# Layer-1 weight prefetch, shared task queue and TensorE modulation products across the layer boundary

A Trainium2 kernel in Tile, reviewed for correctness before it was run.

## The reference

~~~python
import jax, jax.numpy as jnp
from jax import lax
import numpy as np
D_MODEL = 1024
BATCH = 1
SEQ = 256
DEPTH = 2
HEAD_DIM = 64
D_MIX = D_MODEL
RET_HEADS = 4
GMLP_GROUPS = 4
NSA_HEADS = 8
NSA_KV_HEADS = 2
NSA_GROUP = NSA_HEADS // NSA_KV_HEADS
RET_WIDTH = RET_HEADS * HEAD_DIM
GMLP_WIDTH = GMLP_GROUPS * HEAD_DIM
NSA_WIDTH = NSA_HEADS * HEAD_DIM
KV_WIDTH = NSA_KV_HEADS * HEAD_DIM
N_BRANCH = 3
RET_CHUNK = 128
GMLP_CHUNK = 128
CMP_LEN = 32
CMP_STRIDE = 16
CMP_HIDDEN = 128
SEL_BLOCK = 64
SEL_TOPK = 8
WINDOW = 512
NSA_Q_BLOCK = 64
ROPE_THETA = 10000.0
N_EXPERTS = 16
N_EXPERT_GROUPS = 4
EXPERTS_PER_GROUP = N_EXPERTS // N_EXPERT_GROUPS
EXPERT_TOPK = 2
D_EXPERT = 512
NORM_EPS = 1e-6
NEG_INF = -1e30
FORCE_SCORE = 1e4
IN_SPLITS = (RET_WIDTH, RET_WIDTH, RET_WIDTH, RET_WIDTH, GMLP_WIDTH, GMLP_WIDTH, NSA_WIDTH,
             KV_WIDTH, KV_WIDTH, KV_WIDTH, KV_WIDTH, KV_WIDTH, KV_WIDTH, NSA_HEADS * N_BRANCH)
N_IN = sum(IN_SPLITS)
kernel_name = "hybrid_retention_gmlp_nsa_grouped_moe"
def rms_norm(x, g):
    xf = x.astype(jnp.float32)
    y = xf * lax.rsqrt(jnp.mean(xf * xf, axis=-1, keepdims=True) + NORM_EPS)
    return (y * g.astype(jnp.float32)).astype(x.dtype)
def layer_norm(x, g):
    xf = x.astype(jnp.float32)
    mu = jnp.mean(xf, axis=-1, keepdims=True)
    var = jnp.mean(jnp.square(xf - mu), axis=-1, keepdims=True)
    return ((xf - mu) * lax.rsqrt(var + NORM_EPS) * g.astype(jnp.float32)).astype(x.dtype)
def rope(x, pos):
    half = x.shape[-1] // 2
    inv_freq = jnp.power(ROPE_THETA, -jnp.arange(half, dtype=jnp.float32) / half)
    ang = pos.astype(jnp.float32)[..., None] * inv_freq
    cos = jnp.cos(ang)[:, :, None, :]
    sin = jnp.sin(ang)[:, :, None, :]
    xf = x.astype(jnp.float32)
    x1, x2 = xf[..., :half], xf[..., half:]
    return jnp.concatenate([x1 * cos - x2 * sin, x1 * sin + x2 * cos], axis=-1).astype(x.dtype)
def retention(q, k, v, g, pos, norm_g):
    B, S, H, d = q.shape
    C = RET_CHUNK
    nC = S // C
    dt = q.dtype
    q = rope(q, pos)
    k = rope(k, pos) * (d ** -0.5)
    log_gamma = jnp.log1p(-jnp.power(2.0, -5.0 - jnp.arange(H, dtype=jnp.float32)))
    idx = jnp.arange(C, dtype=jnp.float32)
    diff = idx[:, None] - idx[None, :]
    decay_in = jnp.where(diff >= 0, jnp.exp(jnp.maximum(diff, 0.0)[None] * log_gamma[:, None, None]), 0.0).astype(dt)
    decay_q = jnp.exp((idx + 1.0)[:, None] * log_gamma[None]).astype(dt)
    decay_k = jnp.exp((C - 1.0 - idx)[:, None] * log_gamma[None]).astype(dt)
    decay_chunk = jnp.exp(C * log_gamma).astype(dt)
    qc = q.reshape(B, nC, C, H, d).swapaxes(0, 1)
    kc = k.reshape(B, nC, C, H, d).swapaxes(0, 1)
    vc = v.reshape(B, nC, C, H, d).swapaxes(0, 1)
    def step(state, qkv):
        qb, kb, vb = qkv
        inner = jnp.einsum('bnhd,bmhd->bhnm', qb, kb) * decay_in
        o = jnp.einsum('bhnm,bmhe->bnhe', inner, vb)
        o = o + jnp.einsum('bnhd,bhde->bnhe', qb, state) * decay_q[None, :, :, None]
        state = state * decay_chunk[None, :, None, None] + jnp.einsum('bmhd,bmhe->bhde', kb * decay_k[None, :, :, None], vb)
        return state, o
    state0 = jnp.zeros((B, H, d, d), dt)
    _, o = lax.scan(step, state0, (qc, kc, vc))
    o = rms_norm(o.swapaxes(0, 1).reshape(B, S, H, d), norm_g)
    return o.reshape(B, S, H * d) * jax.nn.silu(g)
def chunked_spatial_gating(u, v, ln_g, w_s, b_s):
    B, S, _ = u.shape
    nC = S // GMLP_CHUNK
    u = jax.nn.gelu(u)
    v = layer_norm(jax.nn.gelu(v), ln_g)
    vc = v.reshape(B, nC, GMLP_CHUNK, GMLP_GROUPS, HEAD_DIM)
    causal = jnp.tril(jnp.ones((GMLP_CHUNK, GMLP_CHUNK), dtype=bool))
    w = jnp.where(causal[None], w_s, 0.0)
    s = jnp.einsum('gts,bnsgc->bntgc', w, vc) + b_s.T[None, None, :, :, None]
    return u * s.reshape(B, S, GMLP_WIDTH)
def compress_blocks(kv, pe, w1, w2):
    B, S, G, d = kv.shape
    chunks = kv.reshape(B, S // CMP_STRIDE, CMP_STRIDE, G, d)
    blocks = jnp.concatenate([chunks[:, :-1], chunks[:, 1:]], axis=2)
    h = jax.nn.gelu(jnp.einsum('bnlgd,ldh->bngh', blocks + pe[None, None, :, None, :], w1))
    return jnp.einsum('bngh,hd->bngd', h, w2)
def masked_softmax(s, mask):
    p = jax.nn.softmax(jnp.where(mask, s.astype(jnp.float32), NEG_INF), axis=-1)
    return p * mask
def native_sparse_attention(q, kc_raw, vc_raw, ks, vs, kw, vw, gate_logits, pos,
                            q_norm_g, k_norm_g, pe_k, pe_v, w1_k, w2_k, w1_v, w2_v):
    B, S, H, d = q.shape
    G, R = NSA_KV_HEADS, NSA_GROUP
    dt = q.dtype
    scale = d ** -0.5
    q = rope(rms_norm(q, q_norm_g), pos)
    kc = compress_blocks(kc_raw, pe_k, w1_k, w2_k)
    vc = compress_blocks(vc_raw, pe_v, w1_v, w2_v)
    kc = rope(rms_norm(kc, k_norm_g[0]), pos[:, CMP_LEN - 1::CMP_STRIDE])
    ks = rope(rms_norm(ks, k_norm_g[1]), pos)
    kw = rope(rms_norm(kw, k_norm_g[2]), pos)
    n_cmp = kc.shape[1]
    n_sel = S // SEL_BLOCK
    top_n = min(SEL_TOPK, n_sel)
    cmp_start = jnp.arange(n_cmp) * CMP_STRIDE
    cmp_end = cmp_start + CMP_LEN - 1
    sel_start = jnp.arange(n_sel) * SEL_BLOCK
    overlap = ((cmp_start[:, None] < sel_start[None] + SEL_BLOCK) & (cmp_start[:, None] + CMP_LEN > sel_start[None])).astype(jnp.float32)
    ks_blk = ks.reshape(B, n_sel, SEL_BLOCK, G, d).transpose(0, 3, 1, 2, 4)
    vs_blk = vs.reshape(B, n_sel, SEL_BLOCK, G, d).transpose(0, 3, 1, 2, 4)
    kw_pad = jnp.pad(kw, ((0, 0), (WINDOW, 0), (0, 0), (0, 0)))
    vw_pad = jnp.pad(vw, ((0, 0), (WINDOW, 0), (0, 0), (0, 0)))
    gates = jax.nn.sigmoid(gate_logits.reshape(B, S, G, R, N_BRANCH))
    n_blk = S // NSA_Q_BLOCK
    q_blocks = q.reshape(B, n_blk, NSA_Q_BLOCK, G, R, d).swapaxes(0, 1)
    g_blocks = gates.reshape(B, n_blk, NSA_Q_BLOCK, G, R, N_BRANCH).swapaxes(0, 1)
    b_ix = jnp.arange(B)[:, None, None, None]
    g_ix = jnp.arange(G)[None, :, None, None]
    sel_off = jnp.arange(SEL_BLOCK)
    win_off = jnp.arange(NSA_Q_BLOCK + WINDOW) - WINDOW
    j = jnp.arange(n_sel)
    def block(args):
        i, qb, gb = args
        t = i * NSA_Q_BLOCK + jnp.arange(NSA_Q_BLOCK)
        s_c = jnp.einsum('bqgrd,bngd->bgrqn', qb, kc) * scale
        p_c = masked_softmax(s_c, cmp_end[None, :] <= t[:, None])
        o_c = jnp.einsum('bgrqn,bngd->bqgrd', p_c.astype(dt), vc)
        imp = jnp.einsum('bgrqn,nj->bgqj', p_c, overlap)
        cur = t // SEL_BLOCK
        forced = (j[None] == 0) | (j[None] == cur[:, None]) | (j[None] == cur[:, None] - 1)
        allowed = sel_start[None] <= t[:, None]
        score = jnp.where(forced, FORCE_SCORE, jnp.where(allowed, imp, -1.0))
        _, idx = lax.top_k(score, top_n)
        k_g = ks_blk[b_ix, g_ix, idx]
        v_g = vs_blk[b_ix, g_ix, idx]
        tok = idx[..., None] * SEL_BLOCK + sel_off
        m_s = (tok <= t[None, None, :, None, None]).reshape(B, G, 1, NSA_Q_BLOCK, top_n * SEL_BLOCK)
        s_s = jnp.einsum('bqgrd,bgqkld->bgrqkl', qb, k_g).reshape(B, G, R, NSA_Q_BLOCK, top_n * SEL_BLOCK) * scale
        p_s = masked_softmax(s_s, m_s).reshape(B, G, R, NSA_Q_BLOCK, top_n, SEL_BLOCK)
        o_s = jnp.einsum('bgrqkl,bgqkld->bqgrd', p_s.astype(dt), v_g)
        start = i * NSA_Q_BLOCK
        k_w = lax.dynamic_slice_in_dim(kw_pad, start, NSA_Q_BLOCK + WINDOW, axis=1)
        v_w = lax.dynamic_slice_in_dim(vw_pad, start, NSA_Q_BLOCK + WINDOW, axis=1)
        spos = start + win_off
        m_w = (spos[None] <= t[:, None]) & (t[:, None] - spos[None] < WINDOW) & (spos[None] >= 0)
        s_w = jnp.einsum('bqgrd,bsgd->bgrqs', qb, k_w) * scale
        p_w = masked_softmax(s_w, m_w)
        o_w = jnp.einsum('bgrqs,bsgd->bqgrd', p_w.astype(dt), v_w)
        return gb[..., 0:1] * o_c + gb[..., 1:2] * o_s + gb[..., 2:3] * o_w
    out = lax.map(block, (jnp.arange(n_blk), q_blocks, g_blocks))
    return out.swapaxes(0, 1).reshape(B, S, H * d)
def grouped_moe(h, router_w, router_b, w_gate, w_up, w_down):
    B, S, D = h.shape
    probs = jax.nn.softmax((h @ router_w).astype(jnp.float32), axis=-1)
    sel = (probs + router_b.astype(jnp.float32)).reshape(B, S, N_EXPERT_GROUPS, EXPERTS_PER_GROUP)
    group_score = jnp.sum(lax.top_k(sel, EXPERT_TOPK)[0], axis=-1)
    best_group = jnp.argmax(group_score, axis=-1)
    in_group = (best_group[..., None] == jnp.arange(N_EXPERT_GROUPS))[..., None]
    sel = jnp.where(in_group, sel, NEG_INF).reshape(B, S, N_EXPERTS)
    _, top_idx = lax.top_k(sel, EXPERT_TOPK)
    top_w = jnp.take_along_axis(probs, top_idx, axis=-1)
    top_w = top_w / jnp.sum(top_w, axis=-1, keepdims=True)
    gates = jnp.einsum('bske,bsk->bse', jax.nn.one_hot(top_idx, N_EXPERTS, dtype=jnp.float32), top_w).astype(h.dtype)
    out = jnp.zeros_like(h)
    for e in range(N_EXPERTS):
        a = jax.nn.silu(h @ w_gate[e]) * (h @ w_up[e])
        out = out + (gates[..., e:e + 1] * a) @ w_down[e]
    return out
def setup_inputs(seed: int = 0) -> dict:
    key = jax.random.key(seed)
    ks = jax.random.split(key, 32)
    f32 = jnp.float32
    nrm = lambda k, shape, s: jax.random.normal(k, shape, f32) * s
    L = DEPTH
    return {
        "x": nrm(ks[0], (BATCH, SEQ, D_MODEL), 1.0),
        "c": nrm(ks[1], (BATCH, D_MODEL), 1.0),
        "positions": (jnp.arange(SEQ, dtype=jnp.int32)[None, :] + jax.random.randint(ks[2], (BATCH, 1), 0, 1024, dtype=jnp.int32)),
        "ada_w": nrm(ks[3], (L, D_MODEL, 6 * D_MODEL), 0.5 * D_MODEL ** -0.5),
        "ada_b": nrm(ks[4], (L, 6 * D_MODEL), 0.02),
        "norm_mix_g": 1.0 + nrm(ks[5], (L, D_MODEL), 0.05),
        "norm_ffn_g": 1.0 + nrm(ks[6], (L, D_MODEL), 0.05),
        "w_in": nrm(ks[7], (L, D_MODEL, N_IN), D_MODEL ** -0.5),
        "w_out": nrm(ks[8], (L, D_MIX, D_MODEL), D_MIX ** -0.5),
        "ret_norm_g": 1.0 + nrm(ks[9], (L, RET_HEADS, HEAD_DIM), 0.05),
        "gmlp_ln_g": 1.0 + nrm(ks[10], (L, GMLP_WIDTH), 0.05),
        "gmlp_ws": nrm(ks[11], (L, GMLP_GROUPS, GMLP_CHUNK, GMLP_CHUNK), GMLP_CHUNK ** -0.5),
        "gmlp_b": 1.0 + nrm(ks[12], (L, GMLP_GROUPS, GMLP_CHUNK), 0.05),
        "nsa_q_norm_g": 1.0 + nrm(ks[13], (L, HEAD_DIM), 0.05),
        "nsa_k_norm_g": 1.0 + nrm(ks[14], (L, N_BRANCH, HEAD_DIM), 0.05),
        "cmp_pe_k": nrm(ks[15], (L, CMP_LEN, HEAD_DIM), 0.1),
        "cmp_pe_v": nrm(ks[16], (L, CMP_LEN, HEAD_DIM), 0.1),
        "cmp_w1_k": nrm(ks[17], (L, CMP_LEN, HEAD_DIM, CMP_HIDDEN), (CMP_LEN * HEAD_DIM) ** -0.5),
        "cmp_w2_k": nrm(ks[18], (L, CMP_HIDDEN, HEAD_DIM), CMP_HIDDEN ** -0.5),
        "cmp_w1_v": nrm(ks[19], (L, CMP_LEN, HEAD_DIM, CMP_HIDDEN), (CMP_LEN * HEAD_DIM) ** -0.5),
        "cmp_w2_v": nrm(ks[20], (L, CMP_HIDDEN, HEAD_DIM), CMP_HIDDEN ** -0.5),
        "router_w": nrm(ks[21], (D_MODEL, N_EXPERTS), D_MODEL ** -0.5),
        "router_b": nrm(ks[22], (N_EXPERTS,), 0.01),
        "moe_w_gate": nrm(ks[23], (L, N_EXPERTS, D_MODEL, D_EXPERT), D_MODEL ** -0.5),
        "moe_w_up": nrm(ks[24], (L, N_EXPERTS, D_MODEL, D_EXPERT), D_MODEL ** -0.5),
        "moe_w_down": nrm(ks[25], (L, N_EXPERTS, D_EXPERT, D_MODEL), D_EXPERT ** -0.5),
    }
def reference(x, c, positions, ada_w, ada_b, norm_mix_g, norm_ffn_g, w_in, w_out,
              ret_norm_g, gmlp_ln_g, gmlp_ws, gmlp_b, nsa_q_norm_g, nsa_k_norm_g,
              cmp_pe_k, cmp_pe_v, cmp_w1_k, cmp_w2_k, cmp_w1_v, cmp_w2_v,
              router_w, router_b, moe_w_gate, moe_w_up, moe_w_down):
    B, S, _ = x.shape
    offsets = [int(o) for o in np.cumsum(IN_SPLITS)[:-1]]
    for l in range(DEPTH):
        mod = jax.nn.silu(c) @ ada_w[l] + ada_b[l]
        sh1, sc1, g1, sh2, sc2, g2 = [m[:, None, :] for m in jnp.split(mod, 6, axis=-1)]
        h = rms_norm(x, norm_mix_g[l]) * (1.0 + sc1) + sh1
        z = h @ w_in[l]
        rq, rk, rv, rg, gu, gv, nq, kc, vc, kse, vse, kwi, vwi, gl = jnp.split(z, offsets, axis=-1)
        head = lambda a, n: a.reshape(B, S, n, HEAD_DIM)
        y_ret = retention(head(rq, RET_HEADS), head(rk, RET_HEADS), head(rv, RET_HEADS), rg, positions, ret_norm_g[l])
        y_gmlp = chunked_spatial_gating(gu, gv, gmlp_ln_g[l], gmlp_ws[l], gmlp_b[l])
        y_nsa = native_sparse_attention(
            head(nq, NSA_HEADS), head(kc, NSA_KV_HEADS), head(vc, NSA_KV_HEADS),
            head(kse, NSA_KV_HEADS), head(vse, NSA_KV_HEADS), head(kwi, NSA_KV_HEADS), head(vwi, NSA_KV_HEADS),
            gl, positions, nsa_q_norm_g[l], nsa_k_norm_g[l],
            cmp_pe_k[l], cmp_pe_v[l], cmp_w1_k[l], cmp_w2_k[l], cmp_w1_v[l], cmp_w2_v[l])
        y = jnp.concatenate([y_ret, y_gmlp, y_nsa], axis=-1) @ w_out[l]
        x = x + g1 * y
        h2 = rms_norm(x, norm_ffn_g[l]) * (1.0 + sc2) + sh2
        x = x + g2 * grouped_moe(h2, router_w, router_b, moe_w_gate[l], moe_w_up[l], moe_w_down[l])
    return x
_drawn_inputs = setup_inputs
def setup_inputs(seed=0):
    import zlib
    import numpy as np
    out = dict(_drawn_inputs(seed))
    spreads = {}
    factors = {'gmlp_ln_g': 2.721,
     'nsa_q_norm_g': 3.568,
     'nsa_k_norm_g': 8.0,
     'cmp_pe_k': 3.745,
     'ret_norm_g': 3.321,
     'cmp_pe_v': 2.71,
     'gmlp_b': 3.292}
    for name, (base, spread) in spreads.items():
        noise = np.random.default_rng([zlib.crc32(name.encode()), seed]).standard_normal(out[name].shape)
        drawn = base * np.exp(spread * noise) if base else spread * noise
        out[name] = __import__('jax').numpy.asarray(drawn.astype(out[name].dtype))
    for name, factor in factors.items():
        out[name] = (out[name] * factor).astype(out[name].dtype)
    return out
~~~

## The kernel before

This version passed the check below.

Parts that the change does not touch are left out, as marked.

~~~python
import contextlib
import numpy as np
import concourse.bass as bass
import concourse.tile as tile
from concourse import mybir
from concourse.masks import make_identity
F32 = mybir.dt.float32
F32R = mybir.dt.float32r
BF16 = mybir.dt.bfloat16
I32 = mybir.dt.int32
AF = mybir.ActivationFunctionType
OP = mybir.AluOpType
AX = mybir.AxisListType
PSUM = bass.MemoryType.PSUM
L = 2
S = 256
NE = 16
CAP = 64
RING = 11
RES = 13
ND = 4
CAB = (((0, 2, 15), (0, 0, 16)), ((2, 4, 4), (0, 2, 8), (2, 4, 15), (0, 0, 16)))
TB = 1
PEV = ((3,), ())
LK = 2
F1 = True
F2 = False
ENG4 = (mybir.EngineType.PE, mybir.EngineType.Activation, mybir.EngineType.DVE, mybir.EngineType.SP)
NOVF = 7
OVE = 8
CAB0 = (0, 0)
OFL = LFL = True
GROUPS = (1, 0, 2, 3)
EORD = (0, 1, 2, 3)
WARM = (1, 6)
WV = (0, 1, 5)
NPA = ("0011", "0011")
S4P = ("00000000", "01111111")
WP = (3, 3)
TASKV = ((2, 3, 4, 5), (2, 3, 4, 5))
XRA = ((1, 1), (1, 0))
XSV = ((1, 1), (1, 0))
ADB = "D"
LAG = (0, 0, 1, 3)
FIRST = "a0 00 a1 10 a2 20 a3 a4 01 a5 11 a6 21 a7"
RETJ = (0, 1)
EPS = 1e-6
OVF = True
NEG = -1e30
GK = 2.0 * float(np.sqrt(2.0 / np.pi))
TWO_PI = 2.0 * float(np.pi)
C1 = 6.28125
C2 = 0.0019350051879882812
C3 = TWO_PI - C1 - C2
ORDER = ["s3 cmp s5 a01.0 a01.1 a01.2 a01.3 s4 a02.0 a02.1 o1 o0 a02.2 a02.3 a10.0 a10.1 a10.2 a10.3".split(),
         "s0 s1 s2 cmp s3 a11.0 a11.1 s5 a11.2 a11.3 s4 a12.0 a12.1 o1 o0 a12.2 a12.3".split()]
FILL = [["00000000", "00000000", "10101010", "10100000", "00", "21212121", "2222000000000000", 0],
        ["01010101", "01010101", "00000000", "00101010", "00", "10101010", "2222000000000000", 0, "000000000000000000000000"]]
SM = {}
_o = 0
for _n, _w in (("adab", 48), ("gmix", 8), ("gffn", 8), ("pe", 32), ("retg", 2), ("lng", 2),
               ("qkg", 4), ("w2", 128), ("cT", 8)):
    SM[_n] = (_o, _w)
    _o += _w
SMW = _o
def trunk(tc, I, out):
    nc = tc.nc
    P = 128
    V, A, G, T, Y = nc.vector, nc.scalar, nc.gpsimd, nc.tensor, nc.sync
    import contextlib
    ctx = contextlib.ExitStack()
    with ctx:
        cp = ctx.enter_context(tc.tile_pool(name="cp", bufs=1))
        ring = ctx.enter_context(tc.tile_pool(name="ring", bufs=RING))
        ps = ctx.enter_context(tc.tile_pool(name="ps", bufs=8, space=PSUM))
        up = ctx.enter_context(tc.tile_pool(name="up", bufs=1))
        NB = {"b8": 2, "c6": 2, "f4": 3, "t2": 7, "k1": 7, "wh": 5}
        def tl(cls, shape, name, dt=F32):
            return up.tile([P] + shape, dt, tag=cls, name=name, bufs=NB[cls])
        def sml(shape, name, dt=F32, bufs=1):
            return up.tile([P] + shape, dt, tag="s_" + name, name=name, bufs=bufs)
        def bank(tag="W", name="pw"):
            return ps.tile([P, 512], F32, tag=tag if ND else "b", name=name, bufs=(ND if tag == "D" else 8 - ND))
        def slot(src, name="slot"):
            n = src.shape[-1]
            t = ring.tile([P, 2048], F32, tag="slot", name=name)
            Y.dma_start(t[:, :n], src)
            return t
        def slots(src, name="slot"):
            n = src.shape[-1] // 2
            return [slot(src[:, n * i:n * i + n], name) for i in range(2)]
        sm = [cp.tile([P, SMW], F32, name=f"sm{l}") for l in range(L)]
        xT = cp.tile([P, 8, S], F32, name="xT")
# ... lines 94 to 96 left out
        ident = cp.tile([P, P], F32, name="ident")
        make_identity(nc, ident)
        epsc = cp.tile([P, 3], F32, name="epsc")
        G.memset(epsc[:, 0:1], EPS)
        G.memset(epsc[:, 1:2], 64.0 * EPS)
        G.memset(epsc[:, 2:3], 1.0)
        onesd = cp.tile([P, P], F32, name="onesd")
        G.memset(onesd, 1.0 / 1024)
        def sigm(out, x, scale=-1.0):
            A.activation(out, x, AF.Exp, scale=scale)
            A.activation(out, out, AF.Ln, bias=epsc[:, 2:3])
            A.activation(out, out, AF.Exp, scale=-1.0)
        def gelu(out, x, shape):
# ... lines 110 to 122 left out
        fr = cp.tile([P, 2], F32, name="fr")
# ... lines 124 to 126 left out
        sb_ = cp.tile([P, 1024], F32, name="sb_")
        sigm(sb_, cb_)
        V.tensor_tensor(sb_, sb_, cb_, op=OP.mult)
        sT = cp.tile([P, 8], F32, name="sT")
        scol = cp.tile([P, 8, 32], F32, name="scol")
        sel2 = cp.tile([P, 2], F32, name="sel2")
# ... lines 133 to 137 left out
        cosT = cp.tile([P, S], F32, name="cosT")
        sinT = cp.tile([P, S], F32, name="sinT")
        ang = tl("k1", [S], "ang")
        V.tensor_copy(ang, pi)
        V.tensor_scalar(ang, ang, fr[:, 0:1], None, op0=OP.mult)
        kf = tl("k1", [S], "kf")
        V.tensor_scalar(kf, ang, 1.0 / TWO_PI, 12582912.0, op0=OP.mult, op1=OP.add)
        V.tensor_scalar(kf, kf, -12582912.0, None, op0=OP.add)
        for cst in (C1, C2, C3):
            V.scalar_tensor_tensor(ang, kf, -cst, ang, op0=OP.mult, op1=OP.add)
        V.tensor_scalar(ang, ang, 3.1415925, -3.1415925, op0=OP.min, op1=OP.max)
        def angles(after):
            with tc.issue_after(after):
                A.activation(sinT, ang, AF.Sin, scale=fr[:, 1:2])
                sin_ = A.activation(cosT, ang, AF.Sin, scale=0.5)
            V.tensor_tensor(cosT, cosT, cosT, op=OP.mult)
            V.tensor_scalar(cosT, cosT, -2.0, 1.0, op0=OP.mult, op1=OP.add)
            with tc.issue_after(sin_.ins):
                return exp_ln_tables()
        mods = [cp.tile([P, 48], F32, name=f"mod{l}") for l in range(L)]
        def load_ada(l, q, s):
            return slots(I["adaw"][l, q, s], "adaslot")
        def ada_half(l, q, k, w):
            d = slice(16 * q + 2 * k, 16 * q + 2 * k + 2)
            mv_, ab_ = mods[l][:, d], smv(l, "adab")[:, d]
            for b in range(2):
                wb = w[:, 1024 * b:1024 * b + 1024]
                V.scalar_tensor_tensor(wb, wb, 1.0, sb_, op0=OP.mult, op1=OP.mult, accum_out=mv_[:, b:b + 1])
            V.tensor_tensor(mv_, mv_, ab_, op=OP.add)
        def ada_tasks(l, v, ws):
            ws = [w for p_ in ws for w in p_]
            if v not in PEV[l]:
                return [lambda k=k: ada_half(l, v // 2, 4 * (v % 2) + k, ws[k]) for k in range(4)]
            st = []
            tag = "W" if v in WV else "D"
            def step(k):
                if k == 0:
                    st.append(bank(tag, "pad"))
                for kk in range(2):
                    for hf in range(2):
                        j = 32 * (2 * kk + hf)
                        T.matmul(st[0][j:j + 32, :], scol[:, 2 * k + kk, :], ws[k][:, 1024 * kk + 512 * hf:1024 * kk + 512 * hf + 512],
                                 start=k == 0, stop=k == 3, skip_group_check=True)
                if k == 3:
                    pc = tl("t2", [512], "pc")
                    A.copy(pc, st[0])
                    pt = bank(tag, "pad2")
                    for i in range(4):
                        T.matmul(pt[:, 2 * i:2 * i + 2], pc[:, P * i:P * i + P], sel2, start=True, stop=True)
                    V.tensor_tensor(mod(l, v).rearrange("p (h i) -> p h i", h=2), pt[:, :8].rearrange("p (i h) -> p h i", h=2),
                                    smv(l, "adab")[:, 8 * v:8 * v + 8].rearrange("p (h i) -> p h i", h=2), op=OP.add)
            return [lambda k=k: step(k) for k in range(4)]
        def mod(l, v):
            return mods[l][:, v:16:2] if l == 0 and v < 2 else mods[l][:, 8 * v:8 * v + 8]
        def load_s(l, i):
            return slots(I["win4"][l] if i == 5 else I["win"][l, i], "winslot")
        def half(src, i):
            n = src.shape[-1] // 2
            return [slot(src[:, n * i:n * i + n])]
        a00, ld0 = [], {}
        for w in FIRST.split():
            if w[0] == "a":
                a00 += half(I["adaw"][0, 0, int(w[1]) // 2], int(w[1]) % 2)
            else:
                ld0.setdefault("s" + w[0], []).extend(half(I["win"][0, int(w[0])], int(w[1])))
        bo = cp.tile([P, 2, P], F32, name="bo")
        G.memset(bo, 0.0)
# ... lines 205 to 207 left out
        perm = cp.tile([P, P], F32, name="perm")
# ... lines 209 to 212 left out
        dup = cp.tile([P, 2, P], F32, name="dup")
# ... lines 214 to 216 left out
        identb = cp.tile([P, P], BF16, name="identb")
        V.tensor_copy(identb, ident)
        tri = tl("t2", [2, P], "tri")
        G.memset(tri, 0.0)
        G.affine_select(out=tri, in_=tri, compare_op=OP.is_ge, fill=NEG, base=0,
                        pattern=[[0, 2], [-1, P]], channel_multiplier=1)
        trib = cp.tile([P, 2, P], BF16, name="trib")
        V.tensor_copy(trib, tri)
        ub = cp.tile([P, P], BF16, name="ub")
        G.memset(ub, 0.0)
        G.affine_select(out=ub, in_=ub, compare_op=OP.is_ge, fill=1.0, base=0,
                        pattern=[[-1, P]], channel_multiplier=1)
        oneb = cp.tile([P, P], BF16, name="oneb")
        G.memset(oneb, 1.0)
        zb = cp.tile([P, P], BF16, name="zb")
        G.memset(zb, 0.0)
        cm01 = cp.tile([P, 2, 16], F32, name="cm01")
        G.memset(cm01, 1.0)
        G.affine_select(out=cm01, in_=cm01, compare_op=OP.is_ge, fill=0.0, base=-31,
                        pattern=[[128, 2], [-16, 16]], channel_multiplier=1)
        cmneg = cp.tile([P, 2, 16], F32, name="cmneg")
        G.memset(cmneg, 0.0)
        G.affine_select(out=cmneg, in_=cmneg, compare_op=OP.is_ge, fill=NEG, base=-31,
                        pattern=[[128, 2], [-16, 16]], channel_multiplier=1)
        hm = cp.tile([P, 4, 2], F32, name="hm")
        G.memset(hm, 1.0)
        G.affine_select(out=hm, in_=hm, compare_op=OP.is_ge, fill=0.0, base=0,
                        pattern=[[-16, 4], [-64, 2]], channel_multiplier=1)
        G.affine_select(out=hm, in_=hm, compare_op=OP.is_ge, fill=0.0, base=15,
                        pattern=[[16, 4], [64, 2]], channel_multiplier=-1)
        iot = cp.tile([P, 2, CAP], F32, name="iot")
        G.iota(iot, pattern=[[0, 2], [1, CAP]], base=1, channel_multiplier=0, allow_small_or_imprecise_dtypes=True)
        csel = cp.tile([P, 2, 2, 16], F32, name="csel")
# ... lines 250 to 256 left out
        kcr = cp.tile([P, 2, 16], F32, name="kcr")
        G.memset(kcr, 0.0)
        W4 = cp.tile([P, 8, 16], F32, name="W4")
        G.memset(W4, 0.0)
        cu = cp.tile([P, 2, 24], F32, name="cu")
        G.memset(cu, 0.0)
        dec = cp.tile([P, 4, 256], F32, name="dec")
        rw = cp.tile([P, 8, 16], F32, name="rw")
        rb = cp.tile([P, 16], F32, name="rb")
        sel4 = cp.tile([P, 16], F32, name="sel4")
# ... lines 267 to 269 left out
        def tables(after):
            with tc.issue_after(after):
                exp_ln_tables()
        def rms_r(l, src, last=None):
            pm = bank("W", "pm")
            for c in range(8):
                sq = tl("k1", [S], "sq")
                sq_ = A.activation(sq, src[:, c, :], AF.Square)
                T.matmul(pm[:, :S], onesd, sq, start=c == 0, stop=c == 7)
            if last is not None:
                last(sq_.ins)
            r = tl("k1", [S], "r")
            A.activation(r, pm[:, :S], AF.Ln, bias=epsc[:, 0:1])
            A.activation(r, r, AF.Exp, scale=-0.5)
            return r
        def rms(l, gname, vs, vc, src):
# ... lines 286 to 293 left out
            return h
        wc, fl = [0], [0]
        def whl(wv, n):
            hl = tl("wh", [2, 512], "whl", F32R)
            hi, lo = hl[:, 0, :n], hl[:, 1, :n]
            with contextlib.ExitStack() as st:
                for i_ in fence[1:]:
                    st.enter_context(tc.issue_after(i_))
                A.copy(hi, wv)
                wc[0] += 1
                (G if wc[0] % WP[fl[0]] == 0 else V).tensor_tensor(lo, wv, hi.bitcast(F32), op=OP.subtract)
            return hi, lo
        def mm3(o, a, b, start, stop):
            T.matmul(o, a[0], b[0], start=start, stop=False, skip_group_check=True)
            T.matmul(o, a[0], b[1], start=False, stop=False, skip_group_check=True)
            T.matmul(o, a[1], b[0], start=False, stop=stop, skip_group_check=True)
        def rope_norm(pool, xs, sq, n, nt, gcol, pg, cos, sin, outs, sumidx, eps):
            pr = bank("W", "pr")
            prv = pr[:, :n * nt].rearrange("p (t n) -> p t n", t=nt)
            T.matmul(pr[:, :n * nt], pg, xs, start=True, stop=True)
            pm = bank("W", "pm2")
            pmv = pm[:, :n * nt].rearrange("p (t n) -> p t n", t=nt)
            T.matmul(pm[:, :n * nt], bo[:, sumidx, :], sq, start=True, stop=True)
            r = tl("t2", [nt, n], "rnr")
            A.activation(r, pmv, AF.Ln, bias=eps)
            A.activation(r, r, AF.Exp, scale=-0.5)
            a = tl("t2", [nt, n], "rna")
            b = tl("t2", [nt, n], "rnb")
            cb = cos.unsqueeze(1).to_broadcast([P, nt, n])
            sb = sin.unsqueeze(1).to_broadcast([P, nt, n])
            V.scalar_tensor_tensor(a, xs, gcol, cb, op0=OP.mult, op1=OP.mult)
            V.tensor_tensor(b, prv, sb, op=OP.mult)
            V.tensor_tensor(a, a, b, op=OP.add)
            V.tensor_tensor(outs, a, r, op=OP.mult)
        fence = []
        for l in range(L):
            yy_ = []
            with contextlib.nullcontext():
                for nm in ("yhi", "ylo"):
                    t = ring.tile([P, 8, S], F32R, tag="slot", name=nm)
                    V.tensor_copy(t[:, 0, 0:1], epsc[:, 0:1])
                    yy_.append(t)
            yhi, ylo = yy_
            ld = dict(ld0) if l == 0 else {}
            fl[0] = l
            for n in ORDER[l]:
                if n[0] == "s":
                    ld[n] = load_s(l, int(n[1]))
                elif n == "cmp":
                    ld[n] = slots(I["cmpw"][l], "cmpslot")
                elif n[0] == "o":
                    ld[n] = slots(I["wout"][l, int(n[1])], "woslot")
                else:
                    ld[n] = load_ada(int(n[1]), int(n[2]), int(n[4]))
            tasks = []
            for v in TASKV[l]:
                tasks += ada_tasks(l, v, [ld[f"a{l}{v // 2}.{2 * (v % 2) + i}"] for i in range(2)])
            if l == 0:
                for v in (0, 1):
                    tasks += ada_tasks(1, v, [ld[f"a10.{2 * v + i}"] for i in range(2)])
            def fill(n):
                for _ in range(int(n)):
                    if tasks:
                        tasks.pop(0)()
            if True:
                pp = up
                r = rms_r(l, xT, angles if l == 0 else tables)
                hhi = tl("b8", [8, S], "hhi", F32R)
                hlo = tl("b8", [8, S], "hlo", F32R)
                gs = sml([8], "gs", bufs=2)
                if l:
                    V.scalar_tensor_tensor(gs, mod(l, 1), 1.0, smv(l, "gmix"), op0=OP.add, op1=OP.mult)
                def hchunk(c):
                    if l == 0:
                        ada_half(0, 0, c, a00[c])
                        V.scalar_tensor_tensor(gs[:, c:c + 1], mods[l][:, 2 * c + 1:2 * c + 2], 1.0, smv(l, "gmix")[:, c:c + 1],
                                               op0=OP.add, op1=OP.mult)
                    sh = mod(l, 0)[:, c:c + 1]
                    t = tl("k1", [S], "ht")
                    V.scalar_tensor_tensor(t, xT[:, c, :], gs[:, c:c + 1], r, op0=OP.mult, op1=OP.mult)
                    A.activation(hhi[:, c, :], t, AF.Identity, bias=sh)
                    V.scalar_tensor_tensor(hlo[:, c, :], t, sh, hhi[:, c, :].bitcast(F32), op0=OP.add, op1=OP.subtract)
                if l:
                    for c in range(8):
                        hchunk(c)
                def put(k0, n, src):
                    A.copy(yhi[:, k0:k0 + n, :], src)
                    V.tensor_tensor(ylo[:, k0:k0 + n, :], src, yhi[:, k0:k0 + n, :].bitcast(F32), op=OP.subtract)
                qkg = smv(l, "qkg")
                pgs = []
                for i in range(4):
                    t = sml([P], "pg", bufs=3)
                    V.tensor_scalar(t, perm, qkg[:, i:i + 1], None, op0=OP.mult)
                    pgs.append(t)
                wsT = tl("t2", [4, P], "wsT")
                bsv = sml([2, P], "bsv")
                def small_loads(after):
                    with tc.issue_after(after):
                        A.dma_start(wsT, I["ws"][l].rearrange("p (g t) -> p g t", g=4))
                        A.dma_start(bsv, I["bs"][l].rearrange("p (t n) -> p t n", t=2))
# ... lines 394 to 398 left out
                    G.affine_select(out=wsT, in_=wsT, compare_op=OP.is_ge,
                                    fill=0.0, base=0, pattern=[[0, 4], [1, P]], channel_multiplier=-1)
                def dz(idx, dst_fn, tag="D"):
                    pz = [bank(tag, "pz") for _ in range(2)]
                    def step(c):
                        w = whl(ld[f"s{idx}"][c // 4][:, 512 * (c % 4):512 * (c % 4) + 512], 512)
                        for t in range(4):
                            d = slice(P * t, P * t + P)
                            mm3(pz[t // 2][:, S * (t % 2):S * (t % 2) + S], (w[0][:, d], w[1][:, d]),
                                (hhi[:, c, :], hlo[:, c, :]), c == 0 and t % 2 == 0, c == 7)
                        if c == 7:
                            for t in range(2):
                                dst_fn(2 * t, pz[t].rearrange("p (u n) -> p u n", u=2))
                    return step
                def tm(idx, n, dst_fn, tag="D"):
                    pz = [bank(tag, "pz") for _ in range(2)]
                    def step(c):
                        w = whl(ld[f"s{idx}"][c // 4][:, n * (c % 4):n * (c % 4) + n], n)
                        for tt in range(2):
                            d = slice(P * tt, P * tt + P)
# ... lines 419 to 429 left out
                sqk = tl("t2", [2, S], "sqk")
                def s0(t, pz):
                    if t == 0:
                        small_loads(A.copy(zkc, pz).ins)
                    else:
                        A.copy(zk, pz)
                        A.activation(sqk, pz, AF.Square)
                qn = tl("f4", [4, S], "qn")
                def s1(t, pz):
                    zq = tl("t2", [2, S], "zq")
                    sqq = tl("t2", [2, S], "sqq")
                    A.copy(zq, pz)
                    A.activation(sqq, pz, AF.Square)
                    rope_norm(pp, zq, sqq, S, 2, qkg[:, 0:1], pgs[0], cosT, sinT, qn[:, t:t + 2, :], 1, epsc[:, 1:2])
                vt = tl("f4", [2, 512], "vt")
                def s2(tag):
                    return tm(2, 512, lambda tt, pz: A.copy(vt[:, tt, :], pz), tag)
                if l:
                    run(dz(0, s0), lambda c: fill(FILL[l][8][c]))
                else:
                    steps = [hchunk, dz(0, s0)] + [dz(1, s1)][:LK] + [s2("W")][:LK - 1]
                    for c in range(8 + LAG[-1]):
                        for step, lag in zip(steps, LAG):
# ... lines 453 to 455 left out
                for b in range(2):
                    rope_norm(pp, zk[:, b:b + 1, :], sqk[:, b:b + 1, :], S, 1, qkg[:, 2 + b:3 + b], pgs[2 + b],
                              cosT, sinT, kr[:, b:b + 1, :], 0, epsc[:, 0:1])
                E = tl("f4", [2, 16, 2, 16], "E")
                pe = smv(l, "pe").rearrange("p (v i) -> p v i", v=2)
                for kv in range(2):
# ... lines 462 to 465 left out
                    for hh in range(2):
                        rows = slice(64 * hh, 64 * hh + 64)
                        src = pd[rows, :].rearrange("p (g n i e) -> p i e g n", g=2, n=16, e=2)[:, :, hh]
                        for w in range(2):
                            cp_ = A.copy if w else V.tensor_copy
                            cp_(E[rows, kv, 8 * w:8 * w + 8, :, 0:15], src[:, :, :, w:w + 15])
                def comp():
                    ph = bank("W", "ph")
                    for m in range(8):
                        for j in range(4):
                            kv, par = divmod(j, 2)
                            i = 2 * m + par
                            T.matmul(ph[32 * j:32 * j + 32, :P], E[:, kv, i].rearrange("p g n -> p (g n)"),
                                     ld["cmp"][kv][:, P * i:P * i + P], start=m == 0, stop=m == 7, skip_group_check=True)
                    raw = tl("k1", [P], "raw")
                    A.copy(raw, ph[:, :P])
# ... lines 482 to 511 left out
                rr = tl("f4", [4, S], "rr")
                def s3(t, pz):
                    zr = tl("t2", [2, S], "zr")
                    A.copy(zr, pz)
# ... lines 516 to 526 left out
                gat = sml([2, 24], "gat")
                def s5(tt, pz):
                    sigm(gat[:, tt, :], pz[:, 256:280])
                    gelu(gv[:, tt, :], pz[:, :256], [256])
# ... lines 531 to 619 left out
                def retention(t):
# ... lines 621 to 642 left out
                    V.scalar_tensor_tensor(yr[:, t, :], po[:, :S], smv(l, "retg")[:, t:t + 1], sq, op0=OP.mult, op1=OP.mult)
                def s4(t, pz):
                    if t == 0:
                        e = tl("t2", [2, S], "sge")
# ... lines 647 to 760 left out
def moe(tc, nc, l, env):
# ... lines 762 to 764 left out
    P = 128
    V, A, G, T, Y = nc.vector, nc.scalar, nc.gpsimd, nc.tensor, nc.sync
# ... lines 767 to 779 left out
    if True:
# ... lines 781 to 795 left out
        def tokens():
            for q in range(2):
                for tt in range(2):
# ... lines 799 to 804 left out
                    else:
                        late.append(lambda tt=tt, d=d, xs=xs: V.tensor_tensor(lo[:, tt, d], xs, hi[:, tt, d].bitcast(F32), op=OP.subtract))
        def sm_(shape, nm, dt=F32):
            return sml(shape, nm, dt)
        plv = lg
# ... lines 810 to 820 left out
        for tt in range(2):
            V.scalar_tensor_tensor(sel[:, tt, :], pr[:, tt, :], su[:, tt:tt + 1], rb, op0=OP.mult, op1=OP.add)
        def wins(x, Wt, nm):
            n = x.shape[1]
            for d in range(1, 4):
# ... lines 826 to 918 left out
        lastu = [None]
        def up(xg, xs, w1, gu=None, cs=range(8)):
            gu = gu or bank("W", "pgu")
            for c in cs:
# ... lines 923 to 926 left out
        def act(gu):
# ... lines 928 to 930 left out
            return a
        def turn(a):
            pa = bank("W", "paT")
            for ib in range(2):
# ... lines 935 to 937 left out
            return aT
        def down(aT, wd, pT, gc, flat=False):
            py = bank("W", "py")
            for fc in range(4):
# ... lines 942 to 945 left out
            if flat:
                yy = [tl("f4", [512], f"yy{i}", F32R) for i in range(2)]
                last[0] = A.activation(yy[0], py, AF.Copy, scale=gc).ins
                V.scalar_tensor_tensor(yy[1], py, gc, yy[0].bitcast(F32), op0=OP.mult, op1=OP.subtract)
                return yy
            yy = []
            for hf in range(2):
                r_ = slice(64 * hf, 64 * hf + 64)
                y = tl("f4", [512], f"yy{hf}", F32R)
                ya = A.activation(y[0:64, :], py[r_, :], AF.Copy, scale=gc[r_, :])
                V.scalar_tensor_tensor(y[64:128, :], py[r_, :], gc[r_, :], y[0:64, :].bitcast(F32), op0=OP.mult,
                                       op1=OP.subtract)
                yy.append(y)
                last[0] = ya.ins
            return yy
        def combine(yy, pT, flat=False):
            for u in range(4) if flat else ():
                for i in range(2):
                    for hf in range(2):
                        db, r_ = 4 * hf + u, slice(64 * hf, 64 * hf + 64)
                        T.matmul(mo[db // 2][:, S * (db % 2):S * (db % 2) + S], yy[i][r_, P * u:P * u + P], pT[r_, :],
                                 start=False, stop=False, skip_group_check=True)
            if flat:
                return
            for db in range(8):
                T.matmul(mo[db // 2][:, S * (db % 2):S * (db % 2) + S], yy[db // 4][:, P * (db % 4):P * (db % 4) + P], pT,
                         start=False, stop=False, skip_group_check=True)
        def extras():
            cu = g_["cu"]
            V.tensor_scalar(cu[:, 0, 8:24], nf, -1.0, 0.0, op0=OP.add, op1=OP.max)
            for i, d in enumerate((1, 2, 4, 8)):
# ... lines 977 to 989 left out
        def overflow(eid, ei, cs):
            n = nc.values_load(ei[0:1, NOVF:NOVF + 1], engines=ENG4, min_val=0, max_val=NOVF)
            keep = []
            def load(r):
                er = nc.values_load(ei[0:1, r:r + 1], engines=(mybir.EngineType.SP,), min_val=0, max_val=NE - 1)
                if not keep:
                    keep.append([g_["ring"].tile([P, 2048], F32, tag="slot", name="w1ovf") for _ in range(4)])
                    keep.append([tl_("wh", [1024], "wdo") for _ in range(2)] + [tl_("c6", [2, 1024], "wdo2")])
                src = I["w1"][l][bass.ds(er, 1)]
                for i in range(4):
# ... lines 1000 to 1005 left out
                wb = keep[1][:2] + [keep[1][2][:, 0], keep[1][2][:, 1]]
                return (lambda c, j: wa[c // 2][:, c % 2, j, :]), (lambda fc: wb[fc])
            def round_(r):
                with tc.If(n > r):
                    if r == 0:
                        reuse.append({})
                    w1, wd = load(r)
                    oh = sml([16], "st")
# ... lines 1014 to 1019 left out
                    for tt in range(2):
                        V.scalar_tensor_tensor(sc, rks[:, tt, :], 1.0, oh, op0=OP.mult, op1=OP.mult, accum_out=r2[:, tt:tt + 1])
                        V.scalar_tensor_tensor(sc, gate[:, tt, :], 1.0, oh, op0=OP.mult, op1=OP.mult, accum_out=gs_[:, tt:tt + 1])
                    V.tensor_scalar(r2, r2, -float(r * CAP), None, op0=OP.add)
                    Pd = one_hot(r2)
                    Pr = tl("k1", [2, 2 * CAP], "Pr", F32R)
                    V.tensor_copy(Pr, Pd)
                    xo = gather_few(Pr)
                    gu = up(lambda c: xo[:, c, :], 0, w1)
                    pT, gc = scatter_tables(Pd, gs_.unsqueeze(2), 0)
                    combine(down(turn(act(gu)), wd, pT, gc, OFL), pT, OFL)
                    if r < NOVF - 1:
                        round_(r + 1)
                    if r == 0:
                        reuse.pop()
            round_(0)
        def group(e4):
            Pm = tl("t2", [2, 4 * CAP], "Pm", F32R)
            for tt in range(2):
                V.tensor_tensor(Pm[:, tt, :].rearrange("p (e s) -> p e s", e=4),
                                iot[:, 0:1, :].to_broadcast([P, 4, CAP]),
                                rk[:, tt, 4 * GROUPS[e4]:4 * GROUPS[e4] + 4].unsqueeze(2).to_broadcast([P, 4, CAP]), op=OP.is_equal)
            xg = []
            while late:
                late.pop(0)()
            def piece(c0, u):
                if u == 0:
                    xg.append(tl("t2", [2, 4 * CAP], "xg"))
                return xg[c0 // 2], u
            gather(Pm, 4 * CAP, piece)
            return lambda c: xg[c // 2][:, c % 2, :]
        last = [None, None, None]
        xgs = {0: group(0)}
        pend = None
        for e in range(NE):
            e4, ee = divmod(e, 4)
            eo = EORD[ee]
            er = 4 * GROUPS[e4] + eo
            wa = [t.rearrange("p (c j n) -> p c j n", c=2, j=2) for i in range(2) for t in slots(I["w1"][l, er, i], "w1slot")]
            wb = []
            for i in range(2):
                wb.append(tl("wh", [1024], "wd_"))
                Y.dma_start(wb[i], I["wd"][l, er][:, 1024 * i:1024 * i + 1024])
            w2_ = tl("c6", [2, 1024], "wd2")
            Y.dma_start(w2_, I["wd"][l, er][:, 2048:4096].rearrange("p (f n) -> p f n", f=2))
            wb += [w2_[:, 0], w2_[:, 1]]
            w1 = lambda c, j, wa=wa: wa[c // 2][:, c % 2, j, :]
            wd = lambda fc, wb=wb: wb[fc]
            CA, CB = next(x[:2] for x in CAB[l] if e < x[2]) if ee else CAB0
            gu = up(xgs[e4], CAP * eo, w1, None, range(CA)) if CA else None
            if TB == 0:
                pT, gc = scatter_tables(one_hot(rk[:, :, er]), gate, er)
            if pend:
                aT = turn(pend[0])
            gu = up(xgs[e4], CAP * eo, w1, gu, range(CA, CB))
            if pend:
                combine(down(aT, *pend[1:]), pend[2])
            if TB == 1:
                pT, gc = scatter_tables(one_hot(rk[:, :, er]), gate, er)
            gu = up(xgs[e4], CAP * eo, w1, gu, range(CB, 8))
            if TB == 2:
                pT, gc = scatter_tables(one_hot(rk[:, :, er]), gate, er)
            pend = (act(gu), wd, pT, gc)
            with fence_(rk_, F2):
                g_["fill"](FILL[l][6][e])
            if ee == 3 and e4 < 3:
                xgs[e4 + 1] = group(e4 + 1)
            if e == 0:
                ovf = extras()
            if e == OVE:
                overflow(*ovf)
            if e == RES:
                last[2] = lastu[0]
        combine(down(turn(pend[0]), *pend[1:], LFL), pend[2], LFL)
        for m in (0, 4, 1, 5, 2, 6, 3, 7) if LFL else range(8):
            b, u = m // 2, m % 2
            last[1] = V.scalar_tensor_tensor(xT[:, m, :], mo[b][:, S * u:S * u + S], mod(l, 5)[:, m:m + 1], xT[:, m, :],
                                   op0=OP.mult, op1=OP.add).ins
        return [last[2]] + last[:2]
def pack(inp):
    f = {k: np.asarray(v) for k, v in inp.items()}
    L = 2
    C = np.ascontiguousarray
    o = {}
    o["xT"] = C(f["x"][0].T.reshape(8, 128, 256).transpose(1, 0, 2))
    o["c"] = C(f["c"].reshape(1, 1024))
    o["pos"] = C(f["positions"].reshape(1, 256))
    fr = np.power(np.float32(10000.0), -np.arange(32, dtype=np.float32) / np.float32(32)).astype(np.float32)
    sg = np.concatenate([-np.ones(32, np.float32), np.ones(32, np.float32)])
    o["freq"] = C(np.stack([np.tile(fr, 4), np.tile(sg, 2)], 1))
    lg = np.log1p(-np.power(2.0, -5.0 - np.arange(4)))
    m = np.arange(128)[:, None]
    n = np.arange(256)[None]
    dec = np.stack([np.where(n >= m, np.exp((n - m) * g), 0.0) for g in lg], 1)
    o["decay"] = C((dec / 8).astype(np.float32))
    blk = [8 * v + i for i in range(8) for v in range(2)] + list(range(16, 48))
    aw = f["ada_w"].transpose(0, 2, 1).reshape(L, 48, 128, 1024)
    aw = np.stack([aw[0, blk], aw[1]])
    aw = C(aw.reshape(L, 3, 4, 4, 128, 1024).transpose(0, 1, 2, 4, 3, 5)).reshape(L, 6, 2, 128, 4096)
    nat = f["ada_w"].reshape(L, 2, 4, 128, 6, 1024).transpose(0, 4, 1, 3, 2, 5).reshape(L, 6, 2, 128, 4096)
    for l in range(L):
        for v in PEV[l]:
            aw[l, v] = nat[l, v]
    o["adaw"] = aw.reshape(L, 3, 4, 128, 4096)
    w = f["w_in"].reshape(L, 8, 128, 2840)
    cols = lambda a, b: list(range(a, b))
    q = []
    for j in range(4):
# ... lines 1128 to 1138 left out
    pe = np.stack([f["cmp_pe_k"], f["cmp_pe_v"]], 1).reshape(L, 2, 16, 128).transpose(0, 3, 1, 2).reshape(L, 128, 32)
    t2 = lambda a: a.reshape(L, 2, 128).transpose(0, 2, 1)
    qk = np.concatenate([f["nsa_q_norm_g"][:, None], f["nsa_k_norm_g"]], 1)
    qk = np.concatenate([qk, qk], 2).transpose(0, 2, 1)
    w2 = np.stack([f["cmp_w2_k"], f["cmp_w2_v"]], 2).reshape(L, 128, 128)
    bs = np.repeat(f["gmlp_b"].reshape(L, 2, 2, 1, 128), 64, 3).reshape(L, 2, 128, 128).transpose(0, 2, 1, 3).reshape(L, 128, 256)
    ws = f["gmlp_ws"].transpose(0, 3, 1, 2).reshape(L, 128, 512)
    col = lambda a: a.reshape(L, -1, 128).transpose(0, 2, 1)
    o["sm"] = C(np.concatenate([np.stack([col(f["ada_b"])[0][:, blk], col(f["ada_b"])[1]]), col(f["norm_mix_g"]), col(f["norm_ffn_g"]), pe,
                                t2(f["ret_norm_g"]), t2(f["gmlp_ln_g"]), qk, w2,
# ... lines 1149 to 1151 left out
    o["rw"] = C(f["router_w"].reshape(8, 128, 16).transpose(1, 0, 2))
    o["rb"] = C(np.repeat(f["router_b"][None], 128, 0))
    gu = np.stack([f["moe_w_gate"].reshape(L, 16, 8, 128, 2, 256), f["moe_w_up"].reshape(L, 16, 8, 128, 2, 256)], 5)
    o["w1"] = C(gu.reshape(L, 16, 2, 4, 128, 2, 2, 256).transpose(0, 1, 2, 4, 3, 5, 6, 7)).reshape(L, 16, 2, 128, 4096)
    o["wd"] = C(f["moe_w_down"].reshape(L, 16, 4, 128, 1024).transpose(0, 1, 3, 2, 4)).reshape(L, 16, 128, 4096)
    return o
def kernel(**inputs):
# ... lines 1159 to 1162 left out
    I = {n[:-5]: nc.dram_tensor(n, a.shape, mybir.dt.from_np(a.dtype), kind="ExternalInput").ap() for n, a in arrays.items()}
    out = nc.dram_tensor("out_dram", (128, 8, S), F32, kind="ExternalOutput").ap()
    with tile.TileContext(nc) as tc:
        trunk(tc, I, out)
    r = run_bass_kernel_spmd(nc, [arrays], core_ids=[0])
# ... lines 1168 to 1170 left out
~~~

## The change

The change starts layer 1's weight stream while layer 0's last expert is still running, so the layer boundary is no longer exposed to DMA latency. Most of layer 1's adaLN modulation vectors move from VectorE multiply-reduces to TensorE matmuls. They are run as small tasks in idle TensorE time: at one point per layer, in the tail of layer 0's expert loop, and after layer 1's first norm. The y tiles of layer 1 take their ring slots later, so those slots serve weight loads first, and one task queue now spans both layers.

~~~diff
--- before.py
+++ after.py
@@ -20,9 +20,9 @@
 RES = 13
 ND = 4
 CAB = (((0, 2, 15), (0, 0, 16)), ((2, 4, 4), (0, 2, 8), (2, 4, 15), (0, 0, 16)))
 TB = 1
-PEV = ((3,), ())
+PEV = ((3,), (0, 1, 2, 3, 5))
 LK = 2
 F1 = True
 F2 = False
 ENG4 = (mybir.EngineType.PE, mybir.EngineType.Activation, mybir.EngineType.DVE, mybir.EngineType.SP)
@@ -31,10 +31,10 @@
 CAB0 = (0, 0)
 OFL = LFL = True
 GROUPS = (1, 0, 2, 3)
 EORD = (0, 1, 2, 3)
-WARM = (1, 6)
-WV = (0, 1, 5)
+WARM = (1, 1)
+WV = ((0, 1, 5), (0, 1, 2, 3, 5))
 NPA = ("0011", "0011")
 S4P = ("00000000", "01111111")
 WP = (3, 3)
 TASKV = ((2, 3, 4, 5), (2, 3, 4, 5))
@@ -52,11 +52,12 @@
 C1 = 6.28125
 C2 = 0.0019350051879882812
 C3 = TWO_PI - C1 - C2
 ORDER = ["s3 cmp s5 a01.0 a01.1 a01.2 a01.3 s4 a02.0 a02.1 o1 o0 a02.2 a02.3 a10.0 a10.1 a10.2 a10.3".split(),
-         "s0 s1 s2 cmp s3 a11.0 a11.1 s5 a11.2 a11.3 s4 a12.0 a12.1 o1 o0 a12.2 a12.3".split()]
-FILL = [["00000000", "00000000", "10101010", "10100000", "00", "21212121", "2222000000000000", 0],
-        ["01010101", "01010101", "00000000", "00101010", "00", "10101010", "2222000000000000", 0, "000000000000000000000000"]]
+         "s0 a11.0 a11.1 a11.2 a11.3 s1 s2 cmp s3 s5 yy s4 a12.0 a12.1 o1 o0 a12.2 a12.3".split()]
+FILL = [["00000000", "00000000", "10101010", "10100000", "00", "21212020", "0000000000000000", 8],
+        ["00000000", "00000000", "00000000", "00000000", "00", "10101010", "0000000000000000", 4, "000000000000000000000000"]]
+TAIL = (1, 2, 2, 3)
 SM = {}
 _o = 0
 for _n, _w in (("adab", 48), ("gmix", 8), ("gffn", 8), ("pe", 32), ("retg", 2), ("lng", 2),
                ("qkg", 4), ("w2", 128), ("cT", 8)):
@@ -168,9 +169,9 @@
             ws = [w for p_ in ws for w in p_]
             if v not in PEV[l]:
                 return [lambda k=k: ada_half(l, v // 2, 4 * (v % 2) + k, ws[k]) for k in range(4)]
             st = []
-            tag = "W" if v in WV else "D"
+            tag = "W" if v in WV[l] else "D"
             def step(k):
                 if k == 0:
                     st.append(bank(tag, "pad"))
                 for kk in range(2):
@@ -325,40 +326,49 @@
             V.tensor_tensor(b, prv, sb, op=OP.mult)
             V.tensor_tensor(a, a, b, op=OP.add)
             V.tensor_tensor(outs, a, r, op=OP.mult)
         fence = []
-        for l in range(L):
-            yy_ = []
-            with contextlib.nullcontext():
-                for nm in ("yhi", "ylo"):
-                    t = ring.tile([P, 8, S], F32R, tag="slot", name=nm)
-                    V.tensor_copy(t[:, 0, 0:1], epsc[:, 0:1])
-                    yy_.append(t)
-            yhi, ylo = yy_
-            ld = dict(ld0) if l == 0 else {}
-            fl[0] = l
+        tasks, lds, yys = [], [dict(ld0), {}], [None, None]
+        def fill(n):
+            for _ in range(int(n)):
+                if tasks:
+                    tasks.pop(0)()
+        def y_tiles(l):
+            yys[l] = []
+            for nm in ("yhi", "ylo"):
+                t = ring.tile([P, 8, S], F32R, tag="slot", name=nm)
+                V.tensor_copy(t[:, 0, 0:1], epsc[:, 0:1])
+                yys[l].append(t)
+        def loads(l):
+            ld = lds[l]
             for n in ORDER[l]:
                 if n[0] == "s":
                     ld[n] = load_s(l, int(n[1]))
                 elif n == "cmp":
                     ld[n] = slots(I["cmpw"][l], "cmpslot")
+                elif n == "yy":
+                    y_tiles(l)
                 elif n[0] == "o":
                     ld[n] = slots(I["wout"][l, int(n[1])], "woslot")
                 else:
                     ld[n] = load_ada(int(n[1]), int(n[2]), int(n[4]))
-            tasks = []
             for v in TASKV[l]:
-                tasks += ada_tasks(l, v, [ld[f"a{l}{v // 2}.{2 * (v % 2) + i}"] for i in range(2)])
+                tasks.extend(ada_tasks(l, v, [ld[f"a{l}{v // 2}.{2 * (v % 2) + i}"] for i in range(2)]))
             if l == 0:
                 for v in (0, 1):
-                    tasks += ada_tasks(1, v, [ld[f"a10.{2 * v + i}"] for i in range(2)])
-            def fill(n):
-                for _ in range(int(n)):
-                    if tasks:
-                        tasks.pop(0)()
+                    tasks.extend(ada_tasks(1, v, [ld[f"a10.{2 * v + i}"] for i in range(2)]))
+        for l in range(L):
+            if l == 0:
+                y_tiles(0)
+                loads(0)
+            yhi, ylo = yys[l] or (None, None)
+            ld = lds[l]
+            fl[0] = l
             if True:
                 pp = up
                 r = rms_r(l, xT, angles if l == 0 else tables)
+                if l:
+                    fill(TAIL[3])
                 hhi = tl("b8", [8, S], "hhi", F32R)
                 hlo = tl("b8", [8, S], "hlo", F32R)
                 gs = sml([8], "gs", bufs=2)
                 if l:
@@ -1062,8 +1072,10 @@
                 Y.dma_start(wb[i], I["wd"][l, er][:, 1024 * i:1024 * i + 1024])
             w2_ = tl("c6", [2, 1024], "wd2")
             Y.dma_start(w2_, I["wd"][l, er][:, 2048:4096].rearrange("p (f n) -> p f n", f=2))
             wb += [w2_[:, 0], w2_[:, 1]]
+            if e == NE - 1 and l + 1 < L:
+                g_["loads"](l + 1)
             w1 = lambda c, j, wa=wa: wa[c // 2][:, c % 2, j, :]
             wd = lambda fc, wb=wb: wb[fc]
             CA, CB = next(x[:2] for x in CAB[l] if e < x[2]) if ee else CAB0
             gu = up(xgs[e4], CAP * eo, w1, None, range(CA)) if CA else None
@@ -1089,9 +1101,15 @@
             if e == OVE:
                 overflow(*ovf)
             if e == RES:
                 last[2] = lastu[0]
-        combine(down(turn(pend[0]), *pend[1:], LFL), pend[2], LFL)
+        tail = [g_["fill"] if l + 1 < L else lambda n: None][0]
+        aT = turn(pend[0])
+        tail(TAIL[0])
+        yy = down(aT, *pend[1:], LFL)
+        tail(TAIL[1])
+        combine(yy, pend[2], LFL)
+        tail(TAIL[2])
         for m in (0, 4, 1, 5, 2, 6, 3, 7) if LFL else range(8):
             b, u = m // 2, m % 2
             last[1] = V.scalar_tensor_tensor(xT[:, m, :], mo[b][:, S * u:S * u + S], mod(l, 5)[:, m:m + 1], xT[:, m, :],
                                    op0=OP.mult, op1=OP.add).ins
~~~

## The check

The check is the build for the chip, then a run in the instruction-level simulator with its race detector on. The run must end, and the outputs must be finite and agree with the reference within bounds. The ways it can end:

A. it passes
B. a data race: two accesses to the same memory (SBUF, PSUM or DRAM) that nothing orders, a PSUM bank conflict among them
C. a semaphore race: a wait that different increments can meet, or an increment or clear that is not ordered with a wait and can change what the wait sees
D. deadlock or hang: instructions wait on each other for ever, whether the build finds the cycle, the simulator stops, or the run times out
E. NaN or inf turns up in an output or on the way
F. wrong values: finite, but they differ from the reference by more than the check allows
G. a read of memory that was never written or still holds another tile's data, or an access out of bounds
H. the build refuses the kernel: no space, an operand or instruction that the hardware rules do not allow, or a check of the builder such as low-precision accumulation
I. the chip stops the program with an error

## The review, before the run

**Task counts.** This is the highest risk. `fill` silently does nothing on an empty queue, and a skipped task would leave a column of `mods[1]` unwritten.
- Layer 0 queues 16 tasks from `TASKV[0]` plus 8 for layer 1's v=0,1, so 24.
- `FILL[0]` gives 4 + 2 + 10 = 16 through index 5, then 8 at index 7. That is 24, so the queue is empty when `g_["loads"](l + 1)` runs at e=15.
- `loads(1)` adds 16. `TAIL` takes 1+2+2+3 = 8, which completes v=2 and v=3. `FILL[1][5]` takes 4 (v=4) and `FILL[1][7]` takes 4 (v=5).
- `mod(1,0)` and `mod(1,1)` precede layer 1's `hchunk`. `mod(1,2)` and `mod(1,3)` are finished by `fill(TAIL[3])`.

The sums are exact, with no slack. They rely on the call site of `FILL[l][7]`, which is not shown.

**Ring, 11 slots, first writes in code order.** From expert 15 the order is w1(4), s0(2), a11(8), s1, s2, cmp, s3, s5 (10), yy(2), s4(2), a12.0-1(4), o1, o0 (4), a12.2-3(4).
- With expert 14 still live, 4+4+2 leaves one slot for the first half of `a11.0`, which is all that task step 0 needs.
- Each step reads only `ws[k]`, so slots come back one by one. s0 waits for layer 1's norm, but s0 plus a11 is only 10 slots.
- `yhi` fits after s1..s5 (11 live). `ylo` needs one release, and the first half of s1 frees after four steps of `dz(1, s1)`, which need no y tile.
- After yy, 2+2+4+4 = 12 against 11. One release of s4 or a12.0 suffices, and neither depends on o0.

No cycle was found.

**PSUM.** `WV[1]` puts every TensorE task of layer 1 in "W" (4 banks), leaving the four "D" banks to `mo`.
- In the tail, W first writes run `paT`, `pad`, `py`, `pad2`, `pad`, `pm`, `pad2`.
- `pad2` is first written after `A.copy(pc, st[0])`, so a task group needs only one bank at a time. `pad` beside `py` or `pm` makes two of four.
- The accumulation stays open across steps in its own bank, with one 32-row quadrant per `(kk, hf)`. As the Trainium skill's PSUM page says, a starting matmul clears written-bits only for its bank and the quadrants it writes, so other groups cannot disturb it. All 128×512 words are written before `pc` is copied.

**Layout.** `pack` replaces `aw[l, v]` with `nat[l, v]` for each v in `PEV`, so host layout and device path switch together.
- Slot k holds row chunks 2k and 2k+1, matching `scol[:, 2 * k + kk, :]`.
- Layer 1's bias and `mods[1]` are in natural order. The interleaved `blk` order is layer 0 only.
- v=4 stays on `ada_half`: q=2, columns 32 + 2k, from a12.0 and a12.1.
- Layer 0's v=3 already exercised the same matmul, `sel2` and transpose path.

**Names and closures.** `ada_tasks`, `load_s` and `load_ada` take `l` as a parameter, so calling `loads(1)` while the outer `l` is 0 is safe. `lds[0]` copies `ld0` after it is filled. `yys[1]` is set inside layer 0's expert loop, before the unpack. `g_["loads"]` needs the environment to carry trunk's locals; `g_["ring"]`, `g_["cu"]` and `g_["fill"]` suggest it does.

**Buffers and ordering.** `sb_`, `scol`, `sel2` and `mods` are persistent. `pc` uses t2 (7 slots), where group 3's four `xg` tiles are the main occupants in the tail. Splitting `combine(down(turn(...)))` keeps the same arguments. No instruction named in `fence` reads data that a tail task writes. The y tiles keep their tiny first write, followed by the full `put` writes.

**Numerics.** fp32 matmuls replace fp32 multiply-reduces for the shift, scale and gates. No operand loses width. Only the summation order changes, so a routing flip is remote.

**Overflow branch.** It sits at e=8, before the new loads, and its four ring tiles keep their place.

**WARM.** It falls from 6 to 1 in its second entry. If that is a per-layer repeat count, layer 0 already ran with 1.

The place deserving least trust is the unseen `FILL[l][7]` site: eight TensorE steps with W banks and `pc` tiles now run where nothing ran before.

Chances: A 81%, B 1%, C 1%, D 6%, E 2%, F 4%, G 3%, H 1%, I 1%.

Forecast: A

## The result

The version passed the check.

## An earlier try

An earlier version of this change read memory that it had not written, or went out of bounds:

~~~text
RuntimeError: Attempt to read data for sbuf tensor mod1_118 (id: 24) accessed memory that's partially uninitialized
~~~

From that version to this one:

~~~diff
--- before.py
+++ after.py
@@ -48,19 +48,19 @@
 OVF = True
 NEG = -1e30
 GK = 2.0 * float(np.sqrt(2.0 / np.pi))
 TWO_PI = 2.0 * float(np.pi)
 C1 = 6.28125
 C2 = 0.0019350051879882812
 C3 = TWO_PI - C1 - C2
 ORDER = ["s3 cmp s5 a01.0 a01.1 a01.2 a01.3 s4 a02.0 a02.1 o1 o0 a02.2 a02.3 a10.0 a10.1 a10.2 a10.3".split(),
          "s0 a11.0 a11.1 a11.2 a11.3 s1 s2 cmp s3 s5 yy s4 a12.0 a12.1 o1 o0 a12.2 a12.3".split()]
-FILL = [["00000000", "00000000", "10101010", "10000000", "00", "21212020", "0000000000000000", 8],
+FILL = [["00000000", "00000000", "10101010", "10100000", "00", "21212020", "0000000000000000", 8],
         ["00000000", "00000000", "00000000", "00000000", "00", "10101010", "0000000000000000", 4, "000000000000000000000000"]]
 TAIL = (1, 2, 2, 3)
 SM = {}
 _o = 0
 for _n, _w in (("adab", 48), ("gmix", 8), ("gffn", 8), ("pe", 32), ("retg", 2), ("lng", 2),
                ("qkg", 4), ("w2", 128), ("cT", 8)):
     SM[_n] = (_o, _w)
     _o += _w
 SMW = _o
~~~

## Which parts matter

Each of these was run through the same check:

- the change without its part at lines 24 to 24 (from `PEV = ((3,), ())`) of the kernel before: passed the check

## Why

**Task queue.** This is the place that an earlier try decides. `loads(0)` queues four steps for each v in `TASKV[0]` (16) and four each for v=0,1 of layer 1 (8), so 24. `FILL[0]` asks for 4 ("10101010"), 2 ("10100000"), 10 ("21212020") and 8, so 24. `loads(1)` then queues 16, and `TAIL` (8), `FILL[1][5]` (4) and `FILL[1][7]` (4) take 16.

The earlier try had "10000000" in place of "10100000", so layer 0 asked for 23. One step, the last of v=1 for layer 1, stayed at the head of the queue. It ran as the first task of `TAIL`, and every later task slid back by one.

From `loads(1)` on, 16 of 17 steps were taken. The one left over was step 3 of v=5, the step that writes all eight columns of `mod(1, 5)`. Those columns are read by `mod(l, 5)[:, m:m+1]` at the end of `moe`, so that try was bound to read unwritten words of the tile named `mod1`.

Step 3 of v=4 also slid, from `FILL[1][5]` to `FILL[1][7]`. If the feed-forward norm reads `mod(1, 4)` before that site, its columns 38 and 39 failed first. The message also says "partially uninitialized", which fits a read of all eight columns of `mod(1, 4)` with 38 and 39 unwritten, and not a read of one column of `mod(1, 5)` that nothing wrote; the site is in the omitted lines.

Dependency tracking could not repair this. It orders a traced write before a later read; here no write was traced before the read. `fill` also reports nothing when tasks are left over.

**Ring slots.** Tiles of tag "slot" are first written in code order. `g_["loads"](l + 1)` stands after expert 15's `wa` tiles are made, so layer 1's loads queue behind them. From there s0 and the four a11 loads need 10 of 11 slots, and the a11 slots come back as tasks run in the tail and after the norm.

A plausible slip (not run) is to call `loads(1)` before `wa`. The s0, s1, s2 and later tiles would come first in code and expert 15's w1 tiles after them. The w1 tiles would wait for slots that s0 and its followers hold, while the readers of those tiles stand after expert 15.

**PSUM.** `WV[1]` sends every TensorE modulation task of layer 1 to tag "W", away from the "D" banks. In the tail the W tiles follow as paT, pad, py, pad2, pad, pm, pad2, with four W banks. Each `(kk, hf)` pair starts once, at k=0, in its own 32-row quadrant. By the Trainium skill's PSUM page a starting matmul clears written-bits only for its bank and the quadrants it writes, so the four sums do not disturb each other.

**Layout.** `pack` swaps in `nat[l, v]` for the same `PEV` that `ada_tasks` tests. With `PEV` left at `((3,), ())` the version also passed. The prefetch, the queue and the tail therefore do not depend on the TensorE path: both paths queue four steps per v, so the counts are unchanged. Both layouts agree with the reference within the bounds. Changing only one of the two users of `PEV` would feed rows as columns and give wrong values (not run).

**Not settled.** The site of `FILL[l][7]`, the code that fills the `fence` list and the contents of `g_` are in omitted lines. The pass shows they serve. It does not show the margin, nor whether `WARM` or the y-tile order matters by itself.

## On a chip

The pass does not show that a chip's fp32 matmul sums for the modulation vectors match the simulator's closely enough to leave the expert routing unchanged; nothing shown settles that. Nor does it show that the earlier loads save time. The accumulation does not lean on written-bits left by a previous kernel, because each quadrant's first matmul has `start=k == 0`; this rests on the code and the Trainium skill's PSUM page.

## The review in hindsight

The forecast was right. The deciding step was to put the task counts first and add up the digit strings: "The sums are exact, with no slack." The earlier try broke on exactly that sum, 23 asked for against 24 queued, and the same addition on that version would have exposed it without a run.

Three smaller points. The review stressed that "`fill` silently does nothing on an empty queue", which is the case of asking for too many. The slip that happened was asking for too few, where the leftover shifts every later task.

"a skipped task would leave a column of `mods[1]` unwritten" is too mild for the TensorE path. There only step 3 writes, so losing it leaves all eight columns of a vector unwritten.

Last, it named the unseen `FILL[l][7]` site as least trusted because of W banks and `pc` tiles. The same site carries the end of the exact count, and the count is what the earlier try showed to be fragile. The line on `fence` rests on how that list is filled, which is not printed.

## What to carry to other kernels

When deferred work sits in a queue that hand-written counts drain, add up what is queued and what is drained at every boundary. One count short shifts every later task, and the failure can surface a whole layer away, in a tile whose last piece was never written. For each consumer, check that the step that completes its data is drained before it in code order, because dependency tracking cannot put a write ahead of a read that was traced before it, or supply one that was never traced. An assertion that the queue is empty at the end would have reported the earlier try's leftover task while the kernel was being traced.
